# A change to a kernel

A Trainium2 kernel in raw Bass. Each change is traced through the code before it is run; then its result is given, and at the end why.

## The inputs

From the reference program:

~~~python
D_MODEL = 1024
BATCH = 1
SEQ = 512
DEPTH = 1
CHUNK = 64
EPS = 1e-6
POOL_WINDOWS = (2, 4, 8, 16)
POOL_WIDTH = D_MODEL
POOL_GROUP = POOL_WIDTH // len(POOL_WINDOWS)
LRU_WIDTH = D_MODEL
LRU_BLOCKS = 16
LRU_BLOCK = LRU_WIDTH // LRU_BLOCKS
CONV_WIDTH = 4
LRU_C = 8.0
SB_HEADS = 8
SB_HEAD_DIM = 128
SB_WIDTH = SB_HEADS * SB_HEAD_DIM
Q_BLOCK = 128
N_BRANCH = 3
IN_COLS = POOL_WIDTH + LRU_WIDTH + 3 * SB_WIDTH + N_BRANCH * D_MODEL
D_FF = ((8 * D_MODEL + 3 * 256 - 1) // (3 * 256)) * 256
DEPTH_2 = 2
ROPE_THETA = 10000.0
NORM_EPS = 1e-6
F32 = jnp.float32
SSM_HEAD_DIM = 64
SSM_HEADS = D_MODEL // SSM_HEAD_DIM
SSM_INNER = SSM_HEADS * SSM_HEAD_DIM
SSM_STATE = 128
SSM_GROUPS = 2
SSM_CONV_CH = SSM_INNER + 2 * SSM_GROUPS * SSM_STATE
DIFF_HEAD_DIM = 64
DIFF_HEADS = D_MODEL // (2 * DIFF_HEAD_DIM)
DIFF_WIDTH = DIFF_HEADS * 2 * DIFF_HEAD_DIM
EVEN_SIZES = (SSM_INNER, SSM_CONV_CH, SSM_HEADS, DIFF_WIDTH, DIFF_WIDTH, DIFF_WIDTH)
S5_WIDTH = D_MODEL // 2
def setup_inputs(seed=0):
    out = dict(first_inputs(seed))
    for name, value in second_inputs(seed + 1).items():
        if name != "x":
            out[name + "_2"] = value
    return out
def setup_inputs(seed=0):
    import zlib
    import numpy as np
    out = dict(_drawn_inputs(seed))
    spreads = {}
    factors = {'norm_mix': 2.905,
     'b_gate': 8.0,
     'b_rg': 8.0,
     'b_ig': 8.0,
     'q_norm': 8.0,
     'k_norm': 8.0,
     'norm_ffn': 3.538,
     'norm_mix_2': 6.0,
     'ev_conv_b_2': 21.839,
     'ev_d_skip_2': 200.0,
     'ev_gate_norm_2': 32.447,
     'ev_subln_2': 36.679,
     'od_lam_re_2': 64.0,
     'od_lam_im_2': 42.28,
     'od_log_step_2': 49.848,
     'od_b_re_2': 60.496,
     'od_b_im_2': 56.696,
     'od_c_re_2': 59.36,
     'od_c_im_2': 57.288,
     'od_d_skip_2': 49.288,
     'od_b_glu_2': 200.0,
     'od_q_norm_2': 47.436,
     'od_kv_norm_2': 47.797,
     'norm_ffn_2': 7.887,
     'norm_final_2': 191.746}
    for name, (base, spread) in spreads.items():
        noise = np.random.default_rng([zlib.crc32(name.encode()), seed]).standard_normal(out[name].shape)
        drawn = base * np.exp(spread * noise) if base else spread * noise
        out[name] = jnp.asarray(drawn.astype(out[name].dtype))
    for name, factor in factors.items():
        out[name] = (out[name] * factor).astype(out[name].dtype)
    return out
~~~

## The kernel

This version passes the check below. Parts that the changes do not touch are left out, as marked.

~~~python
from contextlib import ExitStack
from itertools import chain
import numpy as np
import concourse.bass as bass
from concourse import mybir
F32 = mybir.dt.float32
F32R = mybir.dt.float32r
I32 = mybir.dt.int32
ALU = mybir.AluOpType
ACT = mybir.ActivationFunctionType
AX = mybir.AxisListType
P = 128
S = 512
D = 1024
KT = D // P
# ... lines 16 to 22 left out
NS = 5
# ... lines 24 to 59 left out
    + tiles_of("od_in") + tiles_of("uq") + tiles_of("uk") + tiles_of("uv") + tiles_of("glu")
# ... lines 61 to 83 left out
def last_panel(name, t=-1):
    return PARTS[name, t % STAGE[name][0]][-1][0]
# ... lines 86 to 100 left out
TAPS = 4
CH = S // TAPS
# ... lines 103 to 127 left out
TWO_PI = 2.0 * np.pi
ONE_TURN = float(np.nextafter(np.float32(TWO_PI), np.float32(0)))
# ... lines 130 to 132 left out
MAGIC = 1.5 * 2.0**23
# ... lines 134 to 172 left out
        self.eng, self.sem, self.count = eng, sem, 0
# ... lines 174 to 178 left out
    for _ in range(n):
# ... lines 180 to 194 left out
def build(nc, xt, weights, vectors, late, consts, masks, w_gates, positions, out):
    ctx = ExitStack()
    with ctx:
        def sb(name, shape, dt=F32):
            return ctx.enter_context(nc.sbuf_tensor(name, shape, dt))
        def sem(name):
            return ctx.enter_context(nc.semaphore(name))
        X = sb("X", [P, KT, S])
# ... lines 203 to 209 left out
        T = sb("T", [P, 4, S])
        ACC = sb("ACC", [P, S])[:]
        SQ = sb("SQ", [P, S])[:]
        R = sb("R", [P, S])[:]
        small = sb("small", [P, 256])
        cols = sb("cols", [P, 24])
        RT = cols[:, 0:4]
# ... lines 217 to 226 left out
        ps = ctx.enter_context(nc.psum_tensor("ps", [P, 8, S], F32))
        def vec(name, i=0, n=1):
            at = VCOL[name][0] + i
            return V_[:, at:at + n]
        def con(name, rows=slice(0, P)):
            at, n = CCOL[name]
            return C_[rows, at:at + n]
        def mask(name):
            at, n = MCOL[name]
            return CR[:, at:at + n]
# ... lines 237 to 244 left out
        def area(at, *shape):
            n = int(np.prod(shape))
            assert at + n <= ARENA, (at, n)
            return shaped(A[:, at:at + n], shape)
# ... lines 249 to 253 left out
        def parts_at(hi, lo, step_hi=S, step_lo=S):
# ... lines 255 to 258 left out
        VN = area(8192, 2, ST, S)
# ... lines 260 to 267 left out
        SQH = [area(XC_AT, S), area(XC_AT + S, S)]
# ... lines 269 to 285 left out
        XDT = area(XDT_AT, ST, D)
        TRI = [0, 512, 896, 1152, 1280]
        GM = area(GM_AT, 2, TRI[4])
        CS = area(CS_AT, TRI[4])
# ... lines 290 to 296 left out
        VD = [area(at + 4 * S, ST, 2 * P) for at in QV_AT]
        COS, SIN = area(27648, S), area(28160, S)
        POS, ANG, ANG2 = area(24576, S), area(25088, S), area(25600, S)
        EX = area(18432, 4, S)
# ... lines 301 to 305 left out
        OD = area(0, 10, S)
        GS = area(0, 4, S)
        UU = area(5120, 16, CH)
        DIRECT = area(7168, 16, TAPS, 32)
        BW_AT = 9216
        BW = area(BW_AT, 2, 16, P)
# ... lines 312 to 317 stand in the diff
        RQ = area(19968, S)
        LATE_ = area(22528, NL)
        QR = area(22528, 2, S)
        BB = area(24240, 2, 16, TAPS, 16)
# ... lines 322 to 328 stand in the diff
        YC = parts_at(13312, 13312 + 2048)
        YD = parts_at(5120, 7168)
        def h_tile(i):
            return H32[:, i // 8, i % 8, :]
        def four(t):
            return t.rearrange("p (q k) -> p q k", q=4)
        def by_tap(t):
# ... lines 336 to 348 stand in the diff
            at = LCOL[name][0] + i
            return LATE_[:, at:at + n]
        DTN = small[:, 64:128].rearrange("p (t h) -> p t h", t=ST)
# ... lines 352 to 359 stand in the diff
        w_hi_ready = [sem(f"w_hi_ready{i}") for i in range(NS)]
        w_ready = [sem(f"w_ready{i}") for i in range(NS)]
        gemm_done = sem("gemm_done")
        bank_free = [sem(f"bank_free{i}") for i in range(5)]
        v_own, a_own = sem("v_own"), sem("a_own")
# ... lines 365 to 370 left out
        s_small, s_od = sem("small_ready"), sem("od_ready")
# ... lines 372 to 393 left out
        s_ang, s_sin = sem("angles_ready"), sem("sines_ready")
        s_qc, s_vd, s_rot, s_rotf, s_roped = (sem("qk_copied"), sem("v_copied"), sem("rotated"), sem("rotated_read"),
                                              sem("roped"))
        s_sc, s_mx, s_ex, s_pn, s_tr, s_pt, s_dv, s_osq, s_os, s_orms, s_or, s_osp, s_og, s_yb = (
# ... lines 398 to 400 left out
        s_s5p, s_s5a, s_s5t, s_s5w, s_bu, s_buf, s_tab, s_tabx, s_hs, s_ys, s_s5z = (
            sem("s5_params"), sem("s5_params_act"), sem("s5_turned"), sem("s5_in_weights"), sem("bu_ready"),
            sem("bu_read"), sem("table_angles"), sem("tables_ready"), sem("scans_ready"), sem("s5_out_ready"),
            sem("s5_zeroed"))
        s_s5b, s_s5c, s_tapped, s_direct, s_hre, s_him = (
# ... lines 406 to 412 stand in the diff
        block = ctx.enter_context(nc.Block())
        def r(ap):
# ... lines 415 to 437 left out
        def _(sp):
            def panel(p):
                if p >= NS:
                    sp.wait_ge(gemm_done, p - NS + 1)
                src = weights[PSTART[p]:PSTART[p] + P * PSIZE[p]].rearrange("(p c) -> p c", p=P)
                sp.dma_start(w_raw[:, p % NS, 0:PSIZE[p]], src).then_inc(w_loaded[p % NS], 16)
# ... lines 444 to 476 stand in the diff
            sp.wait_ge(s_out, 16 * KT)
        @block.gpsimd
        def _(pool):
            state = {"lo": 0}
            def lo_to(end):
                for p in range(state["lo"], min(end, PANELS)):
                    n = PSIZE[p] // 2
                    pool.wait_ge(w_hi_ready[p % NS], p // NS + 1)
                    for c in (slice(0, n), slice(n, 2 * n)):
                        sub = nc.gpsimd.tensor_tensor(w_lo[:, p % NS, c], w_raw[:, p % NS, c],
                                                      w_hi[:, p % NS, c].bitcast(F32), ALU.subtract)
                    sub.then_inc(w_ready[p % NS], 1)
                state["lo"] = max(state["lo"], end)
            lo_to(last_panel("down2") + 3)
            pool.wait_ge(gemm_done, last_panel("down2") + 1)
            for at, n in ((BW_AT, 4096), (13312, 5120)):
# ... lines 493 to 508 stand in the diff
                    pool.wait_ge(s_ys, s - 1)
                h_im = S5H[s % 2][1]
                nc.gpsimd.tensor_tensor(h_im, g_re, sn, ALU.mult)
                nc.gpsimd.tensor_tensor(S5T[1], g_im, cs, ALU.mult).then_inc(s_him, 1)
# ... lines 513 to 516 left out
        def _(pe):
            mm_ = nc.tensor.matmul
            def units(tile, x, arrive=None):
# ... lines 520 to 523 left out
                for p, k0, n in PARTS[tile]:
                    pe.wait_ge(w_ready[p % NS], p // NS + 1)
                    for k in range(k0, k0 + n):
# ... lines 527 to 532 left out
                        mm = mm_(ps[:, bank, :], r(wl), xh, start=False, stop=(k == kt - 1))
                        if k == k0 + n - 1:
                            mm.then_inc(gemm_done, 1)
                        yield
            def token_units(tile, x):
                kt = PARTS[tile][-1][1] + PARTS[tile][-1][2]
                for bank, use in USE[tile]:
                    if use:
                        pe.wait_ge(bank_free[bank], use)
                for q in range(ST):
                    o = ps[:, USE[tile][q // 2][0], 256 * (q % 2):256 * (q % 2) + 256]
                    for p, k0, n in PARTS[tile]:
                        pe.wait_ge(w_ready[p % NS], p // NS + 1)
                        for k in range(k0, k0 + n):
                            c = slice(256 * (k - k0), 256 * (k - k0) + 256)
                            wh, wl = w_hi[:, p % NS, c], w_lo[:, p % NS, c]
                            xh, xl = r(x[0](k)[:, P * q:P * q + P]), r(x[1](k)[:, P * q:P * q + P])
                            mm_(o, xh, r(wh), start=(k == 0), stop=False)
                            mm_(o, xh, r(wl), start=False, stop=False)
                            mm = mm_(o, xl, r(wh), start=False, stop=(k == kt - 1))
                            if q == ST - 1 and k == k0 + n - 1:
                                mm.then_inc(gemm_done, 1)
                            if k % 2:
                                yield
            def tile(name, t, x, arrive=None):
                for _ in units((name, t), x, arrive):
                    pass
# ... lines 560 to 562 left out
            def norm_cols(n, bank=6):
                pe.wait_ge(s_acc, NORM[n] + 1)
                for b in range(ST):
                    mm = mm_(ps[:, bank, b:b + 1], ACC[:, P * b:P * b + P], con("ones")[:, 0:1], start=True, stop=True)
                mm.then_inc(s_ncol, 1)
            def norm_spread(n, bank=7, rt=RT):
# ... lines 569 to 571 left out
                for b in range(ST):
                    mm = mm_(ps[:, bank, P * b:P * b + P], rt[:, b:b + 1].to_broadcast([P, P]), con("ident"),
                             start=True, stop=True)
                mm.then_inc(s_nspread, 1)
            def head_sums(i):
# ... lines 577 to 581 left out
                mm.then_inc(s_hnmm, 1)
            def head_spread(i):
# ... lines 584 to 590 left out
                mm.then_inc(s_hnb, 1)
# ... lines 592 to 825 left out
            def value_sums(head):
# ... lines 827 to 835 left out
                mm.then_inc(s_dv, 1)
            def square_sum(head):
# ... lines 838 to 841 left out
                mm.then_inc(s_os, 1)
            def root_spread(head):
# ... lines 844 to 847 left out
                mm.then_inc(s_osp, 1)
            def attend_diff(fill):
                scores(0)
                for c in range(32):
# ... lines 852 to 860 left out
                    for kb in range(i + 1):
                        mm = nc.tensor.transpose(ps[:, 6, P * kb:P * kb + P], EX[:, 2 * (c % 2), P * kb:P * kb + P],
                                                 con("ident"))
                    mm.then_inc(s_tr, 1)
# ... lines 865 to 890 left out
            tile("od_in", 2, HX)
            norm_spread("mix3")
            for t in (3, 4, 5):
                tile("od_in", t, HX)
            pe.wait_ge(s_s5b, 1)
            pe.wait_ge(s_s5c, 1)
            skip = LCOL["skip"][0]
            mm_(ps[:, 4, :], con("ident", slice(96, 128)), LATE_[96:128, skip:skip + S], start=True, stop=False)
            for t in range(16):
                for c in range(2):
                    mm = mm_(ps[:, 4, 32 * t:32 * t + 32], BW[:, c, t, :], C0[:, c, t, :], start=False,
                             stop=(t == 15 and c == 1))
            mm.then_inc(s_tapped, 1)
            def turn_b(b):
# ... lines 905 to 908 left out
                for q in range(4):
                    n = 4 * b + q
                    mm = nc.tensor.transpose(ps[:, 5 - b % 2, P * q:P * q + P], BW[:, n // 16, n % 16, :], con("ident"))
                mm.then_inc(s_s5t, 1)
            tile("od_in", 6, HX)
            for b in range(4):
                turn_b(b)
            tile("od_in", 7, HX)
# ... lines 917 to 919 left out
            tile("od_in", 8, HX)
            norm_spread("cq")
            tile("od_in", 9, HX)
            norm_cols("ckv")
            norm_spread("ckv")
# ... lines 925 to 931 stand in the diff
                                 UU[:, 4 * s + q, :], start=True, stop=True)
                mm.then_inc(s_bu, 1)
            def outputs_of(s):
                h_re, h_im = S5H[s % 2]
                if s:
                    pe.wait_ge(s_gelu, s)
                pe.wait_ge(s_hre, s + 1)
                pe.wait_ge(s_him, 2 * s + 2)
                for q in range(4):
# ... lines 941 to 943 left out
                    mm = mm_(ps[:, 2, at + 1:at + CH], CW[:, 1, t, :], h_im[:, at:at + CH - 1], start=False, stop=True)
                mm.then_inc(s_ys, 1)
            def rotate_mla(i):
                if i:
                    pe.wait_ge(s_rotf, 16 + i)
                    pe.wait_ge(s_qc, 16 + i)
                else:
# ... lines 951 to 956 stand in the diff
            inputs_of(0)
# ... lines 958 to 961 left out
            for t in range(3):
                tile("uq", t, QC)
            pe.wait_ge(s_s5c, 2)
# ... lines 965 to 1002 stand in the diff
                        mm = mm_(ps[64 * a:64 * a + 64, 3, P * kb:S], VM[:, kb, 64 * h:64 * h + 64],
                                 probs_mla(pair, a)[:, kb, P * kb:S], start=(kb == 0), stop=(kb == 3))
                mm.then_inc(s_dv, 1)
            def fill_mla():
                pe.wait_ge(s_yg, 4)
                for t in range(4):
                    yield from units(("glu", t), YG)
                pe.wait_ge(s_yc, 4)
                for t in range(8):
                    yield from units(("out3a", t), YC)
            for b in range(2):
# ... lines 1014 to 1019 stand in the diff
                pair, i = divmod(s, 4)
                n = MLA_FILL[s]
# ... lines 1022 to 1027 stand in the diff
                    pe.wait_ge(s_pt, 32 + s)
                for a in range(2):
                    for kb in range(i + 1):
                        mm = nc.tensor.transpose(ps[:, 6 + a, P * kb:P * kb + P], T[:, 2 * (s % 2) + a, P * kb:P * kb + P],
                                                 con("ident"))
                mm.then_inc(s_tr, 1)
# ... lines 1034 to 1044 left out
        def _(act):
# ... lines 1046 to 1048 left out
            def hi_to(end):
                for p in range(state["hi"], min(end, PANELS)):
                    act.wait_ge(w_loaded[p % NS], 16 * (p // NS + 1))
                    nc.scalar.copy(w_hi[:, p % NS, 0:PSIZE[p]], w_raw[:, p % NS, 0:PSIZE[p]]
                                   ).then_inc(w_hi_ready[p % NS], 1)
                state["hi"] = max(state["hi"], end)
            def finished(name, t):
                hi_to(last_panel(name, t) + 4)
                act.wait_ge(gemm_done, last_panel(name, t) + 1)
# ... lines 1058 to 1064 left out
            def root(n, bank=6):
                act.wait_ge(s_ncol, NORM[n] + 1)
                A_(ROOT, ps[:, bank, 0:4], ACT.Sqrt, bias=con("eps"), scale=1.0 / NORMS[NORM[n]][2]).then_inc(s_root, 1)
            def x_squares(name, n):
                for t in range(8):
                    hi_to(last_panel(name, t) + 4)
# ... lines 1071 to 1083 stand in the diff
            act.wait_ge(s_con, 16)
            def copy_qk(half, t):
                name = ("qk_a", "qk_b")[half]
                i, (bank, _) = 8 * half + t, USE[name, t][0]
# ... lines 1088 to 1091 left out
            def copy_rows(tile, dst, ready, rms=True):
                for q in range(ST):
                    bank = USE[tile][q // 2][0]
                    link(A_(dst(q), ps[:, bank, 256 * (q % 2):256 * (q % 2) + 256], ACT.Copy,
                            scale=RT[:, q:q + 1] if rms else 1.0))
                    if q % 2:
                        act.sem_inc(bank_free[bank], 1)
                act.sem_inc(ready, 1)
# ... lines 1100 to 1106 left out
            A_(HS, small[:, 96:128], ACT.Sqrt, bias=con("eps"), scale=1.0 / P).then_inc(s_hnrms, 1)
# ... lines 1108 to 1111 left out
            def log_terms(c):
# ... lines 1113 to 1118 left out
                A_(t, t, ACT.Ln, bias=1.0).then_inc(s_l, 1)
            def attend(half, beside):
# ... lines 1121 to 1124 left out
                for c in range(first, end):
# ... lines 1126 to 1133 left out
                    A_(WT[:, TRIK[j]:TRIK[j] + w], T[:, 2 + c % 2, 0:w], ACT.Exp).then_inc(s_w, 1)
            def beside_a(s):
# ... lines 1136 to 1142 left out
                if s == 12:
                    act.wait_ge(s_hnq, 2)
                    A_(HS, small[:, 96:128], ACT.Sqrt, bias=con("eps"), scale=1.0 / P).then_inc(s_hnrms, 1)
# ... lines 1146 to 1158 left out
            def gate_sigmoid(i, t):
# ... lines 1160 to 1162 left out
                A_(T[:, q, :], T[:, q, :], ACT.Sigmoid, bias=vec("b_gate", 8 * i + t)).then_inc(s_sig, 1)
                hi_to(last_panel(f"gate{i}", t) + 5)
            def lru_acts(j):
# ... lines 1166 to 1179 left out
                for t, q in pair:
                    A_(T[:, 2 + q, :], T[:, 2 + q, :], ACT.Sqrt, scale=-1.0).then_inc(s_lsq, 1)
# ... lines 1182 to 1257 left out
            for s in range(32):
# ... lines 1259 to 1262 left out
                for a in range(2):
                    act.wait_ge(s_seg, 2 * s + a + 1)
                    A_(T[:, 2 * (s % 2) + a, 0:w], ps[:, 4 + a, 0:w], ACT.Exp,
                       bias=CN[:, i, 2 * pair + a:2 * pair + a + 1]).then_inc(s_e, 1)
# ... lines 1267 to 1276 left out
            def exponentials(c):
# ... lines 1278 to 1281 left out
                for a in range(2):
                    b = 50 + 4 * (c % 2) + a
                    link(A_(EX[:, 2 * (c % 2) + a, 0:w], ps[:, 4 + a, 0:w], ACT.Exp,
                            scale=0.125, bias=small[:, b:b + 1], accum_out=small[:, b + 2:b + 3]))
                    act.sem_inc(s_ex, 1)
# ... lines 1287 to 1296 left out
            def head_root(head):
                act.wait_ge(s_os, head + 1)
                A_(cols[:, 12:16], ps[:, 7, 0:4], ACT.Sqrt, bias=con("eps"), scale=1.0 / P).then_inc(s_orms, 1)
# ... lines 1300 to 1320 left out
            def s5_scales(j):
# ... lines 1322 to 1325 left out
                if j == 4:
                    act.wait_ge(s_s5p, 1)
                    link(A_(s5[:, 1], s5[:, 1], ACT.Exp))
                    link(A_(s5[:, 3], s5[:, 2], ACT.Sin))
                    link(A_(s5[:, 4], s5[:, 2], ACT.Sin, scale=0.5))
                    act.sem_inc(s_s5a, 1)
            ffn(2, "mix3", s5_scales)
# ... lines 1333 to 1354 stand in the diff
                for c, name in enumerate(("c_re", "c_im")):
                    spread = A_(C0[rows, c, :, 16 * half:16 * half + 16], col(name)[rows], ACT.Copy, scale=(1.0, -1.0)[c])
            spread.then_inc(s_s5c, 1)
            for half in range(2):
                rows = slice(64 * half, 64 * half + 64)
                for c in range(2):
# ... lines 1361 to 1371 stand in the diff
            for t in range(4, 7):
# ... lines 1373 to 1382 stand in the diff
                hi_to(last_panel("od_in", t) + 4)
                act.wait_ge(s_od, t + 1)
# ... lines 1385 to 1391 stand in the diff
                finished(name, t)
                dst = KN[:, t, :] if name == "uk" else QR[:, t, :] if t < 2 else QN[:, t - 2, :]
                link(nc.scalar.copy(dst, ps[:, bank, :]))
                act.sem_inc(bank_free[bank], 1)
                if name == "uq" and t < 2:
                    act.sem_inc(s_qc, 1)
                hi_to(last_panel(name, t) + 5)
# ... lines 1399 to 1424 stand in the diff
                act.wait_ge(s_mx, 32 + s + 1)
                if s >= 2:
# ... lines 1427 to 1433 stand in the diff
                for name, t in DONE_MLA.get(s, []):
                    hi_to(last_panel(name, t) + 5)
                    if name == "glu":
                        bank = USE[name, t][0][0]
# ... lines 1438 to 1444 stand in the diff
            for s in range(16):
                pair, i = divmod(s, 4)
# ... lines 1447 to 1452 stand in the diff
                for a in range(2):
                    copied = nc.scalar.copy(probs_mla(pair, a)[:, 0:i + 1, P * i:P * i + P],
# ... lines 1455 to 1461 left out
        def _(dve):
# ... lines 1463 to 1468 left out
            def split(dst, k, src, s):
                hi, lo = dst[0](k), dst[1](k)
                link(v.tensor_copy(hi, src))
                link(v.tensor_tensor(lo, src, hi.bitcast(F32), ALU.subtract))
                dve.sem_inc(s, 1)
            def scaled(dst, k, src, gain, s):
                hi, lo = dst[0](k), dst[1](k)
                link(v.tensor_scalar(hi, src, gain, None, ALU.mult))
                link(v.scalar_tensor_tensor(lo, src, gain, hi.bitcast(F32), ALU.mult, ALU.subtract))
                dve.sem_inc(s, 1)
            def add_square(n, k):
                dve.wait_ge(s_sq, SQ_BASE[n] + k + 1)
                link(v.tensor_tensor(ACC, ACC, SQ, ALU.add))
                dve.sem_inc(s_sqadd, 1)
                if k == NORMS[NORM[n]][1] - 1:
                    dve.sem_inc(s_acc, 1)
# ... lines 1485 to 1521 left out
            def log1p(out_, e, t, t2):
                for _ in log1p_steps(out_, e, t, t2):
# ... lines 1524 to 1533 stand in the diff
            log1p(small[:, 16:24], small[:, 8:16], small[:, 32:40], small[:, 40:48])
            link(v.tensor_scalar(small[:, 0:8], vec("lru_lambda", 0, 8), -1.0, 0.0, ALU.mult, ALU.max))
# ... lines 1536 to 1569 left out
            def keep(c):
# ... lines 1571 to 1582 left out
                v.tensor_tensor(sp_[:, 0:P], sp_[:, 0:P], con("causal01"), ALU.mult).then_inc(s_sp, 1)
# ... lines 1584 to 1901 left out
            for c in range(32):
# ... lines 1903 to 1906 left out
                dve.wait_ge(s_ex, 2 * c + 2)
# ... lines 1908 to 2002 left out
            def od(t):
                scaled_out("od_in", t, OD[:, t, :])
                dve.sem_inc(s_od, 1)
# ... lines 2006 to 2019 stand in the diff
                link(v.tensor_copy(hi, src))
                link(v.tensor_tensor(lo, src, hi.bitcast(F32), ALU.subtract))
# ... lines 2022 to 2025 left out
            for half in range(2):
                rows = slice(64 * half, 64 * half + 64)
                for c in range(2):
                    link(v.tensor_copy(BW[rows, c].rearrange("p t (j h n) -> p t j h n", j=TAPS, h=2)[:, :, :, half, :],
                                       BB[rows, c]))
            dve.sem_inc(s_s5b, 1)
            od_taps(2)
# ... lines 2033 to 2040 stand in the diff
            dve.wait_ge(s_tapped, 1)
            def tapped(rows):
                return ps[rows, 4, :].rearrange("p (t c) -> p t c", t=16)
            link(v.tensor_copy(DIRECT[:, :, 3, :], tapped(slice(0, P))))
            for i in range(3):
                for j in range(i + 1):
                    lag = 3 - i + j
                    link(v.tensor_copy(DIRECT[32 * j:32 * j + 32, :, i, :], tapped(slice(32 * lag, 32 * lag + 32))))
            dve.sem_inc(s_direct, 1)
            od(6)
# ... lines 2051 to 2056 stand in the diff
            copy_rms("cq", RQ)
            add_square("ckv", 1)
# ... lines 2059 to 2065 left out
            def rope_mla(i):
# ... lines 2067 to 2070 left out
                dve.sem_inc(s_rotf, 1)
# ... lines 2072 to 2074 left out
            def recurrence(s):
# ... lines 2076 to 2097 left out
                link(v.tensor_tensor(h_re, g_re, cs_, ALU.mult))
                link(v.tensor_tensor(tmp, g_im, sn_, ALU.mult))
# ... lines 2100 to 2115 stand in the diff
                split_gelu(m)
            def mla_maxima(s):
# ... lines 2118 to 2124 stand in the diff
                split(YD, pair, ps[:, 3, :], s_ym)
# ... lines 2126 to 2137 stand in the diff
                link(v.tensor_tensor(X[:, t, :], X[:, t, :], ps[:, bank, :], ALU.add))
                dve.sem_inc(bank_free[bank], 1)
# ... lines 2140 to 2149 left out
            for s in range(16):
# ... lines 2151 to 2153 left out
                dve.wait_ge(s_ex, 64 + 2 * s + 2)
# ... lines 2155 to 2173 left out
def pack(inputs):
# ... lines 2175 to 2183 left out
    uq = f["od_w_uq_2"][0].reshape(384, 8, 96)
    uq_nope, uq_rope = uq[:, :, :64].reshape(384, 512), uq[:, :, 64:].reshape(384, 256)
    ukv = f["od_w_ukv_2"][0].reshape(256, 8, 128)
    uk = np.ascontiguousarray(ukv[:, :, :64]).reshape(256, 512)
    uv = np.ascontiguousarray(ukv[:, :, 64:]).reshape(256, 512)
# ... lines 2189 to 2239 left out
        "b_glu": tiles(f["od_b_glu_2"]), "od_q_norm": tiles(f["od_q_norm_2"]),
# ... lines 2241 to 2253 left out
        "time": np.tile(np.arange(0, S, TAPS, dtype=np.float32), (P, 1)), "skip": skip.reshape(P, 512),
# ... lines 2255 to 2280 left out
~~~

## The check

Each version is built for the chip and then run in the instruction-level simulator with its race detector on. The run must end, and the outputs must be finite and agree with the reference within bounds. A version can fail by a data race, a semaphore race, a deadlock, NaN or inf, wrong values, a read of memory that it has not written, or a refusal by the build. The simulator fills memory that was never written with NaN and refuses most reads of bytes that still belong to an earlier tile. The race detector takes semaphore waits and drains, with what follows from them, as order. Queue order serves between TensorE's matmuls and transposes, except in the row-tile case below; on another engine it does not order a compute instruction's write after an earlier compute instruction's read, whatever the distance. It also counts as data races, when nothing orders them, two engines on one PSUM bank and 32-partition quadrant, reads included; two matmuls from different row tiles of one tiling mode into one bank and quadrant; and two Pool instructions in which different Q7 cores both read or both write the same 16 partitions, the cores being counted from each operand's start partition. A wait on an engine's compute instruction covers its earlier compute instructions. Most reads of SBUF or PSUM bytes last written under another tensor's name are refused, padding included.

## Change 1, to the kernel above

~~~diff
--- before.py
+++ after.py
@@ -312,6 +312,8 @@
         CW = area(13312, 2, 16, P)
         C0 = area(17408, 2, 16, 32)
         SG = [area(17408, S), area(17920, S)]
+        POWERS = area(28336, 21, 16)
+        HALF_B = POWERS[:, 16, 0:4]
         KN = area(18432, 4, S)
         COSM, SINM = area(20480, S), area(20992, S)
         POSM, ANGM, ANGM2 = area(21504, S), area(22016, S), area(19968, S)
@@ -322,7 +324,6 @@
         CC = area(26288, 2, 16, TAPS, 16)
         QN = area(24240, 4, S)
         VM = area(26288, ST, S)
-        POWERS = area(28336, 21, 16)
         QC = (lambda k: rounded(18432 + S * k)), (lambda k: rounded(S * (4 + k)))
         KC = (lambda k: rounded(21504 + S * k)), (lambda k: rounded(S * (7 + k)))
         YG = parts_at(BW_AT, BW_AT + 2048)
@@ -336,13 +337,15 @@
             return t.rearrange("p (i k) -> p k i", i=TAPS)
         def in_time(t):
             return t.rearrange("p (k i) -> p k i", i=TAPS)
-        TURN, WHOLE = T[:, 2, :], T[:, 3, :]
-        SINES = [[T[:, 0, :], T[:, 1, :]]] + [[h_tile(2 * i), h_tile(2 * i + 1)] for i in range(3)]
+        TURNS = [area(26288 + S * s, S) for s in range(4)]
+        WHOLES = [area(24240 + S * s, S) for s in range(4)]
+        SINES = [[T[:, 0, :], T[:, 1, :]], [T[:, 2, :], T[:, 3, :]], [h_tile(0), h_tile(1)], [h_tile(2), h_tile(3)]]
         S5X = [h_tile(6), h_tile(7)]
         S5G = [h_tile(8), h_tile(9)]
         S5H = [[h_tile(10 + 2 * i), h_tile(11 + 2 * i)] for i in range(2)]
         S5T = [h_tile(14), h_tile(15)]
         S5_BANKS = (4, 6)
+        MLA_BANKS = (4, 5, 2)
         def probs_mla(pair, a):
             return H32[:, pair % 2, 4 * a:4 * a + 4, :]
         def lvec(name, i=0, n=1):
@@ -352,8 +355,7 @@
         CN = small[:, 128:192].rearrange("p (t h) -> p t h", t=ST)
         HS = small[:, 64:96]
         s5 = small[:, 64:256].rearrange("p (a b) -> p a b", a=12)
-        s_moved = [sem(f"quarter_moved{i}") for i in range(4)]
-        X_MOVED, U_MOVED, GELU_MOVED = 16, 16 + 256, 16 + 512
+        s_xin = [sem(f"x_loaded{i}") for i in range(4)]
         s_vec, s_con, s_msk, s_late, s_gw, s_pos = (sem("vectors_loaded"), sem("consts_loaded"), sem("masks_loaded"), sem("late_loaded"),
                                              sem("gate_w_loaded"), sem("positions_loaded"))
         w_loaded = [sem(f"w_loaded{i}") for i in range(NS)]
@@ -406,7 +408,7 @@
             sem("b_spread"), sem("c_spread"), sem("taps_ready"), sem("direct_ready"), sem("states_re_ready"),
             sem("states_im_ready"))
         s_yc = sem("y_s5_ready")
-        s_turn, s_whole, s_gelu = sem("turns_ready"), sem("whole_turns_ready"), sem("gelu_ready")
+        s_turn, s_gelu, s_regrouped, s_gs = sem("turns_ready"), sem("gelu_ready"), sem("s5_regrouped"), sem("s5_copied")
         s_yg, s_gsig, s_ym, s_mq = sem("glu_in_ready"), sem("glu_gate_ready"), sem("y_odd_ready"), sem("latents_ready")
         s_vm = sem("v_mla_ready")
         s_fin, s_out = sem("final_ready"), sem("out_stored")
@@ -444,33 +446,15 @@
             def x_part(i):
                 sp.dma_start(X[:, 2 * i:2 * i + 2, :],
                              xt[2 * P * i:2 * P * i + 2 * P, :].rearrange("(k p) s -> p k s", p=P)
-                             ).then_inc(s_moved[i], 16)
+                             ).then_inc(s_xin[i], 16)
+            panel(0)
             x_part(0)
-            panel(0)
             panel(1)
             x_part(1)
             x_part(2)
             x_part(3)
-            def u_by_tap(m):
-                sp.wait_ge(s_od, m + 1)
-                for q in range(4):
-                    for j in range(TAPS):
-                        sp.dma_start(UU[32 * j:32 * j + 32, 4 * m + q, :], OD[32 * q:32 * q + 32, m, CH * j:CH * j + CH]
-                                     ).then_inc(s_moved[m], 16)
-            def gelu_by_channel(m):
-                sp.wait_ge(s_gelu, m + 1)
-                for q in range(4):
-                    for i in range(TAPS):
-                        sp.dma_start(GS[32 * q:32 * q + 32, m, CH * i:CH * i + CH], UU[32 * i:32 * i + 32, 4 * m + q, :]
-                                     ).then_inc(s_moved[m], 16)
-            gelu_after = (("uq", 2), ("uq", 5), ("uk", 3), ("uv", 1))
             for p in range(2, PANELS):
                 panel(p)
-                for m in range(4):
-                    if p == last_panel("od_in", m) + NS:
-                        u_by_tap(m)
-                    if p == last_panel(*gelu_after[m]) + NS:
-                        gelu_by_channel(m)
             for k in range(KT):
                 sp.wait_ge(s_fin, k + 1)
                 sp.dma_start(out[P * k:P * k + P, :], area(S * k, S)).then_inc(s_out, 16)
@@ -493,16 +477,9 @@
                 nc.gpsimd.memset(A[:, at:at + n], 0.0).then_inc(s_s5z, 1)
                 lo_to(state["lo"] + 1)
             nc.gpsimd.memset(A[:, 7168:7168 + 2048], 0.0).then_inc(s_s5z, 1)
-            lo_to(last_panel("od_in", 4))
-            def fractions(s):
-                pool.wait_ge(s_whole, s + 1)
-                nc.gpsimd.tensor_tensor(TURN, TURN, WHOLE, ALU.subtract).then_inc(s_tab, 1)
-            fractions(0)
             lo_to(last_panel("od_in") + 3)
             for s in range(4):
                 (sn, cs), (g_re, g_im) = SINES[s], S5G
-                if s < 3:
-                    fractions(s + 1)
                 lo_to(last_panel(("uq", "uq", "uk", "uv")[s], (1, 4, 2, 1)[s]) + 3)
                 pool.wait_ge(s_hs, s + 1)
                 if s >= 2:
@@ -925,7 +902,7 @@
             def inputs_of(s):
                 if s >= 2:
                     pe.wait_ge(s_buf, s - 1)
-                pe.wait_ge(s_moved[s], U_MOVED)
+                pe.wait_ge(s_od, s + 1)
                 for c in range(2):
                     for q in range(4):
                         mm = mm_(ps[:, S5_BANKS[s % 2] + c, CH * q:CH * q + CH], BW[:, c, 4 * s + q, :],
@@ -951,6 +928,17 @@
                     pe.wait_ge(s_od, 10)
                 mm_(ps[:, 3, :], con("rot32"), QR[:, i - 1, :] if i else OD[:, 9, :], start=True, stop=True
                     ).then_inc(s_rot, 1)
+            def regroup(m):
+                pe.wait_ge(s_gelu, m + 1)
+                if m:
+                    pe.wait_ge(s_gs, m)
+                else:
+                    pe.wait_ge(s_rotf, 16 + 3)
+                for i in range(TAPS):
+                    for q in range(4):
+                        mm = mm_(ps[32 * q:32 * q + 32, 3, CH * i:CH * i + CH], con("ident")[:, 32 * i:32 * i + 32],
+                                 UU[:, 4 * m + q, :], start=True, stop=True)
+                mm.then_inc(s_regrouped, 1)
             for b in range(4):
                 pe.wait_ge(bank_free[b], uses_through(b, "od_in"))
             pe.wait_ge(s_s5w, 8)
@@ -965,38 +953,48 @@
             outputs_of(0)
             inputs_of(2)
             rotate_mla(1)
-            for t in range(3, 6):
-                tile("uq", t, QC)
+            tile("uq", 3, QC)
+            tile("uq", 4, QC)
             rotate_mla(2)
+            tile("uq", 5, QC)
             outputs_of(1)
             inputs_of(3)
             pe.wait_ge(s_mq, 5)
-            for t in range(4):
-                tile("uk", t, KC)
+            tile("uk", 0, KC)
+            tile("uk", 1, KC)
+            regroup(0)
+            tile("uk", 2, KC)
+            tile("uk", 3, KC)
             outputs_of(2)
-            for i in range(2):
-                for _ in token_units(("uv", i), KC):
-                    pass
+            for _ in token_units(("uv", 0), KC):
+                pass
+            regroup(1)
+            for _ in token_units(("uv", 1), KC):
+                pass
             outputs_of(3)
+            regroup(2)
             def mla_scores(s):
                 pair, i = divmod(s, 4)
                 w = P * i + P
+                banks = [MLA_BANKS[(2 * s + a) % 3] for a in range(2)]
                 if s:
-                    pe.wait_ge(s_ex, 64 + 2 * s)
+                    pe.wait_ge(s_ex, 64 + 2 * s - 1)
                 for a in range(2):
                     rows = slice(64 * a, 64 * a + 64)
-                    mm_(ps[:, 4 + a, 0:w], QN[rows, pair, P * i:P * i + P], KN[rows, pair, 0:w], start=True, stop=False)
+                    mm_(ps[:, banks[a], 0:w], QN[rows, pair, P * i:P * i + P], KN[rows, pair, 0:w], start=True, stop=False)
                 for a in range(2):
                     h = 2 * pair + a
                     rows = slice(32 * (h % 4), 32 * (h % 4) + 32)
-                    mm_(ps[:, 4 + a, 0:w], QR[rows, h // 4, P * i:P * i + P], OD[rows, 9, 0:w], start=False, stop=False)
+                    mm_(ps[:, banks[a], 0:w], QR[rows, h // 4, P * i:P * i + P], OD[rows, 9, 0:w], start=False, stop=False)
                 for a in range(2):
-                    mm_(ps[:, 4 + a, P * i:w], mask("ident"), mask("neg_chunk"), start=False, stop=True
+                    mm_(ps[:, banks[a], P * i:w], mask("ident"), mask("neg_chunk"), start=False, stop=True
                         ).then_inc(s_sc, 1)
             def mla_values(pair):
                 pe.wait_ge(s_pt, 32 + 4 * pair + 4)
                 if pair:
                     pe.wait_ge(s_og, 8 + pair)
+                else:
+                    pe.wait_ge(s_gs, 4)
                 for kb in range(4):
                     for a in range(2):
                         h = 2 * pair + a
@@ -1014,6 +1012,7 @@
                 pe.wait_ge(bank_free[b], uses_through(b, "uv"))
             pe.wait_ge(s_vm, 2)
             pe.wait_ge(s_roped, 16 + 3)
+            pe.wait_ge(s_gelu, 4)
             fill = fill_mla()
             mla_scores(0)
             for s in range(16):
@@ -1022,6 +1021,8 @@
                 run(fill, n // 2)
                 if s + 1 < 16:
                     mla_scores(s + 1)
+                if s == 0:
+                    regroup(3)
                 run(fill, n - n // 2)
                 pe.wait_ge(s_pn, 32 + s + 1)
                 if s:
@@ -1071,13 +1072,14 @@
                     act.wait_ge(s_x, X_BASE[name] + t + 1)
                     square(n, t, X[:, t, :])
             act.dma_start(V_[:], vectors).then_inc(s_vec, 16)
+            hi_to(2)
             act.dma_start(C_[:], consts).then_inc(s_con, 16)
             act.dma_start(MASKS32, masks).then_inc(s_msk, 16)
-            hi_to(2)
             for k in range(KT):
-                act.wait_ge(s_moved[k // 2], X_MOVED)
+                act.wait_ge(s_xin[k // 2], 16)
                 square("mix", k, X[:, k, :])
-            hi_to(4)
+                if k == 1:
+                    hi_to(NS)
             act.wait_ge(s_vec, 16)
             link(A_(small[:, 0:8], vec("lru_lambda", 0, 8), ACT.Abs))
             A_(small[:, 8:16], small[:, 0:8], ACT.Exp, scale=-1.0).then_inc(s_small, 1)
@@ -1333,22 +1335,16 @@
             act.dma_start(POSM.bitcast(I32), positions.to_broadcast([P, S])).then_inc(s_pos, 16)
             hi_to(last_panel("od_in", 1) + 4)
             root("mix3")
-            def turns(s):
-                for q in range(4):
-                    turn = A_(TURN[:, CH * q:CH * q + CH], lvec("time", 0, CH), ACT.Copy,
-                              scale=s5[:, 2, 4 * s + q:4 * s + q + 1])
-                turn.then_inc(s_turn, 1)
             def sines(s):
                 sn, cs = SINES[s]
                 act.wait_ge(s_tab, s + 1)
-                A_(sn, TURN, ACT.Sin, scale=ONE_TURN)
-                link(A_(cs, TURN, ACT.Sin, scale=ONE_TURN / 2))
+                A_(sn, TURNS[s], ACT.Sin, scale=ONE_TURN)
+                link(A_(cs, TURNS[s], ACT.Sin, scale=ONE_TURN / 2))
                 link(A_(cs, cs, ACT.Square))
                 A_(cs, cs, ACT.Identity, scale=-2.0, bias=con("ones")[:, 0:1]).then_inc(s_tabx, 1)
             def col(name):
                 return lvec(name, 0, 256).rearrange("p (t c) -> p t c", t=16)
             act.wait_ge(s_s5p, 2)
-            turns(0)
             act.wait_ge(s_s5z, 2)
             for half in range(2):
                 rows = slice(64 * half, 64 * half + 64)
@@ -1361,11 +1357,12 @@
                     spread = nc.scalar.copy(CW[rows, c].rearrange("p t (i h n) -> p t i h n", i=TAPS, h=2)[:, :, :, half, :],
                                             CC[rows, c])
             spread.then_inc(s_s5c, 1)
+            act.wait_ge(s_s5c, 2)
+            for t in range(16):
+                turn = A_(TURNS[t // 4][:, CH * (t % 4):CH * (t % 4) + CH], lvec("time", 0, CH), ACT.Copy,
+                          scale=s5[:, 2, t:t + 1])
+            turn.then_inc(s_turn, 1)
             hi_to(last_panel("od_in", 4) + 4)
-            act.wait_ge(s_ang, 2)
-            link(A_(SINM, ANGM, ACT.Sin))
-            A_(COSM, ANGM, ACT.Sin, scale=0.5).then_inc(s_sin, 1)
-            sines(0)
             def copy_b(b):
                 act.wait_ge(s_s5t, b + 1)
                 nc.scalar.copy(A[:, BW_AT + 512 * b:BW_AT + 512 * b + 512], ps[:, 5 - b % 2, :]).then_inc(s_s5w, 1)
@@ -1373,10 +1370,16 @@
                 hi_to(last_panel("od_in", t) + 4)
                 act.wait_ge(s_od, t + 1)
                 square("cq", t - 4, OD[:, t, :])
+            hi_to(last_panel("od_in", 6) + 5)
+            act.wait_ge(s_ang, 2)
+            link(A_(SINM, ANGM, ACT.Sin))
+            A_(COSM, ANGM, ACT.Sin, scale=0.5).then_inc(s_sin, 1)
+            sines(0)
             for b in range(4):
                 copy_b(b)
             hi_to(last_panel("od_in", 7) + 4)
             root("cq")
+            sines(1)
             for b in range(4, 8):
                 copy_b(b)
             for t in range(7, 9):
@@ -1385,7 +1388,6 @@
                 square("ckv", t - 7, OD[:, t, :])
             hi_to(last_panel("od_in", 9) + 4)
             root("ckv")
-            turns(1)
             hi_to(last_panel("od_in") + 5)
             def latent(name, t):
                 bank = USE[name, t][0][0]
@@ -1399,26 +1401,34 @@
             def gelu(s):
                 act.wait_ge(s_ys, s + 1)
                 A_(UU[:, 4 * s:4 * s + 4, :], four(ps[:, 2, :]), ACT.Gelu_apprx_tanh).then_inc(s_gelu, 1)
+            def halve(m):
+                act.wait_ge(s_regrouped, m + 1)
+                A_(in_time(GS[:, m, :]), by_tap(ps[:, 3, :]), ACT.Copy, scale=0.5).then_inc(s_gs, 1)
+            def values(i):
+                finished("uv", i)
+                copy_rows(("uv", i), lambda q: VM[:, q, 256 * i:256 * i + 256], s_vm, False)
             act.wait_ge(gemm_done, last_panel("od_in") + 1)
-            sines(1)
-            turns(2)
+            sines(2)
             latent("uq", 0)
+            sines(3)
             latent("uq", 1)
-            sines(2)
-            turns(3)
             latent("uq", 2)
-            sines(3)
             gelu(0)
             for t in range(3, 6):
                 latent("uq", t)
             gelu(1)
-            for t in range(4):
-                latent("uk", t)
+            latent("uk", 0)
+            latent("uk", 1)
+            halve(0)
+            latent("uk", 2)
+            latent("uk", 3)
             gelu(2)
-            for i in range(2):
-                finished("uv", i)
-                copy_rows(("uv", i), lambda q: VM[:, q, 256 * i:256 * i + 256], s_vm, False)
+            values(0)
+            halve(1)
+            values(1)
             gelu(3)
+            halve(2)
+            nc.scalar.preload_act_table_set("exp_and_others")
             hi_to(last_panel("uv") + 5)
             def mla_exponentials(s):
                 w = P * (s % 4) + P
@@ -1427,7 +1437,7 @@
                     act.wait_ge(s_tr, 32 + s - 1)
                 for a in range(2):
                     b = 50 + 4 * (s % 2) + a
-                    link(A_(T[:, 2 * (s % 2) + a, 0:w], ps[:, 4 + a, 0:w], ACT.Exp, scale=96.0 ** -0.5,
+                    link(A_(T[:, 2 * (s % 2) + a, 0:w], ps[:, MLA_BANKS[(2 * s + a) % 3], 0:w], ACT.Exp, scale=96.0 ** -0.5,
                             bias=small[:, b:b + 1], accum_out=small[:, b + 2:b + 3]))
                     act.sem_inc(s_ex, 1)
             def beside_mla(s):
@@ -1438,7 +1448,7 @@
                         finished(name, t)
                         if t >= 2:
                             act.wait_ge(s_yc, t - 1)
-                        link(A_(SG[t % 2], ps[:, bank, :], ACT.Sigmoid, bias=vec("b_glu", t)))
+                        link(A_(SG[t % 2], ps[:, bank, :], ACT.Tanh, scale=0.5, bias=HALF_B[:, t:t + 1]))
                         act.sem_inc(bank_free[bank], 1)
                         act.sem_inc(s_gsig, 1)
             mla_exponentials(0)
@@ -1447,6 +1457,8 @@
                 beside_mla(s - 1)
                 if s + 1 < 16:
                     mla_exponentials(s + 1)
+                if s == 0:
+                    halve(3)
                 act.wait_ge(s_tr, 32 + s + 1)
                 if pair >= 2 and i == 0:
                     act.wait_ge(s_dv, 8 + pair - 1)
@@ -1524,10 +1536,10 @@
                     pass
             dve.wait_ge(s_vec, 16)
             for k in range(KT):
-                dve.wait_ge(s_moved[k // 2], X_MOVED)
+                dve.wait_ge(s_xin[k // 2], 16)
                 scaled(HX, k, X[:, k, :], vec("norm_mix", k), s_h)
-                if k:
-                    add_square("mix", k)
+            for k in range(1, KT):
+                add_square("mix", k)
             link(v.memset(UP[:, :, 0:PAD], 0.0))
             link(v.memset(U[:, :, 0:PAD], 0.0))
             dve.wait_ge(s_small, 1)
@@ -2006,14 +2018,18 @@
             def od_taps(t):
                 done("od_in", t)
                 bank = bank_of("od_in", t)
-                link(v.tensor_tensor(OD[:, t, :].rearrange("p (j k) -> p j k", j=TAPS),
-                                     ps[:, bank, :].rearrange("p (k j) -> p j k", j=TAPS),
-                                     R.rearrange("p (k j) -> p j k", j=TAPS), ALU.mult))
+                for q in range(4):
+                    rows = slice(32 * q, 32 * q + 32)
+                    for j in range(TAPS):
+                        move = v.tensor_tensor(UU[32 * j:32 * j + 32, 4 * t + q, :],
+                                               ps[rows, bank, :].rearrange("p (k j) -> p j k", j=TAPS)[:, j, :],
+                                               R[rows, :].rearrange("p (k j) -> p j k", j=TAPS)[:, j, :], ALU.mult)
+                link(move)
                 dve.sem_inc(bank_free[bank], 1)
                 dve.sem_inc(s_od, 1)
-            def whole(s):
-                dve.wait_ge(s_turn, s + 1)
-                v.tensor_scalar(WHOLE, TURN, MAGIC, MAGIC, ALU.add, ALU.subtract).then_inc(s_whole, 1)
+            def fractions(s):
+                link(v.tensor_scalar(WHOLES[s], TURNS[s], MAGIC, MAGIC, ALU.add, ALU.subtract))
+                v.tensor_tensor(TURNS[s], TURNS[s], WHOLES[s], ALU.subtract).then_inc(s_tab, 1)
             def latents(dst, k, src, gain, root):
                 hi, lo = dst[0](k), dst[1](k)
                 link(v.scalar_tensor_tensor(src, src, gain, root, ALU.mult, ALU.mult))
@@ -2033,8 +2049,10 @@
             angles(POSM, con("freq32"), ANGM, ANGM2, 32)
             dve.sem_inc(s_ang, 1)
             od_taps(3)
-            whole(0)
+            dve.wait_ge(s_turn, 1)
+            fractions(0)
             od(4)
+            fractions(1)
             od(5)
             add_square("cq", 1)
             dve.wait_ge(s_s5z, 3)
@@ -2051,6 +2069,9 @@
             add_square("cq", 2)
             dve.wait_ge(s_sin, 2)
             cosine(COSM)
+            fractions(2)
+            fractions(3)
+            link(v.tensor_scalar(HALF_B, vec("b_glu", 0, 4), 0.5, None, ALU.mult))
             od(7)
             rms("cq")
             od(8)
@@ -2100,16 +2121,10 @@
                 link(v.tensor_tensor(h_re, h_re, tmp, ALU.subtract))
                 dve.sem_inc(s_hre, 1)
             def split_gelu(m):
-                dve.wait_ge(s_moved[m], GELU_MOVED)
-                hi, lo = YG[0](m), YG[1](m)
-                link(v.tensor_copy(in_time(hi), by_tap(GS[:, m, :])))
-                link(v.tensor_tensor(in_time(lo), by_tap(GS[:, m, :]), in_time(hi.bitcast(F32)), ALU.subtract))
-                dve.sem_inc(s_yg, 1)
-            whole(1)
+                dve.wait_ge(s_gs, m + 1)
+                scaled(YG, m, GS[:, m, :], 2.0, s_yg)
             for s in range(4):
                 recurrence(s)
-                if s < 2:
-                    whole(s + 2)
                 if s < 3:
                     rope_mla(s)
             for m in range(3):
@@ -2118,7 +2133,8 @@
                 b = 50 + 4 * (s % 2)
                 for a in range(2):
                     dve.wait_ge(s_sc, 64 + 2 * s + a + 1)
-                    link(v.tensor_reduce(small[:, b + a:b + a + 1], ps[:, 4 + a, 0:P * (s % 4) + P], AX.X, ALU.max))
+                    link(v.tensor_reduce(small[:, b + a:b + a + 1], ps[:, MLA_BANKS[(2 * s + a) % 3], 0:P * (s % 4) + P],
+                                         AX.X, ALU.max))
                 v.tensor_scalar(small[:, b:b + 2], small[:, b:b + 2], -96.0 ** -0.5, None, ALU.mult).then_inc(s_mx, 1)
             def mla_tile(pair):
                 dve.wait_ge(s_dv, 8 + pair + 1)
@@ -2126,12 +2142,8 @@
                 dve.sem_inc(s_og, 1)
             def glu_out(t):
                 dve.wait_ge(s_gsig, t + 1)
-                gs = by_tap(GS[:, t, :])
-                link(v.tensor_tensor(gs, gs, in_time(SG[t % 2]), ALU.mult))
-                hi, lo = YC[0](t), YC[1](t)
-                link(v.tensor_copy(in_time(hi), gs))
-                link(v.tensor_tensor(in_time(lo), gs, in_time(hi.bitcast(F32)), ALU.subtract))
-                dve.sem_inc(s_yc, 1)
+                link(v.scalar_tensor_tensor(GS[:, t, :], SG[t % 2], 1.0, GS[:, t, :], ALU.add, ALU.mult))
+                split(YC, t, GS[:, t, :], s_yc)
             def add_s5(t):
                 done("out3a", t)
                 bank = bank_of("out3a", t)
~~~

### Trace

1. Hunks in order.
 - POWERS moves up; HALF_B is POWERS[:, 16, 0:4], columns 28592 to 28596.
 - TURNS (26288 to 28336) and WHOLES (24240 to 26288) replace TURN/WHOLE. SINES[1] becomes T[2], T[3]; SINES[2], SINES[3] become h_tile 0 to 3. MLA_BANKS = (4, 5, 2).
 - s_moved and s_whole go; s_xin, s_regrouped and s_gs come.
 - SP: panel(0) goes first, and the u_by_tap and gelu_by_channel DMAs are removed.
 - Pool: fractions removed.
 - PE: inputs_of waits s_od; regroup(m) added on bank 3; rotate_mla(2) moves before uq 5; scores rotate over three banks.
 - ACT: start order, all turns at once, sines moved, halve, a table preload, Tanh for Sigmoid.
 - DVE: squares after the scalings, od_taps writes UU, fractions, HALF_B, split_gelu, glu_out.

2. Start. DVE scales all eight k, waiting only on s_xin, then runs add_square(1..7). If ACT's next square waits for the SQ reader, it waits on DVE, and DVE's scalings need nothing from ACT. ACT's `hi_to(NS)` at k == 1 needs panels 2 to 4, which SP issues with no gemm_done wait (p < NS). No cycle.

3. od_taps layout. The old path gave UU[32j+c, 4m+q, k] = OD[32q+c, m, 128j+k], which is ps[32q+c, 4k+j] times R. The new path reads `(k j) -> p j k` at j from rows 32q and writes rows 32j: the same element. For t=0, q=3, j=2 it reads partitions 96..127 and writes UU[64:96, 3, :]. Operands: one PSUM and one SBUF input, both starting at 32q, so the Trainium skill's hang over two SBUF inputs in different quadrants cannot apply. DVE already copies PSUM rows 32·lag to rows 32·j for DIRECT. `link(move)` stands before both increments and `inputs_of` waits s_od s+1. UU (5120 to 7168) does not meet OD (0 to 5120), DIRECT or BW.

4. TURNS over CC. ACT's last CC copy increments s_s5c, and `act.wait_ge(s_s5c, 2)` precedes the first turn, so the reads printed are done. POWERS starts at 28336, where TURNS ends. The scale column s5[:, 2, t] is covered by s_s5p 2, and block t % 4 of tile t // 4 matches the old 4s+q.

5. WHOLES over BB. DVE's BW copies from BB are linked and precede fractions(0). Next owners: QN (24240) is written by latent("uq", 2), after sines(3) waited s_tab 4. VM (26288) is written in values(0), after linked sines and gelu(2). LATE_ from 22528: uq 0 overwrites its first 512 columns, but all turns now finish before DVE's s_turn, which leads to s_tab.

6. Sine targets. sines(1) writes T[2], T[3], no longer TURN/WHOLE. sines(2) and (3) write h_tile 0 to 3, and both follow `gemm_done, last_panel("od_in") + 1`, so PE has stopped reading any alias of H32 there. Could ACT block early? Before sines(0) it waits s_od 7, then s_ang 2; DVE reaches od(6) without s_sin. fractions(0) and (1) need only s_turn 1, which ACT posted earlier. fractions(2) and (3) follow s_sin 2, posted before sines(0). Order closes.

7. regroup. lhsT is ident[:, 32i:32i+32] with K=128 and M=32, output partitions 32q, columns 128i: UU[32i+c, 4m+q, k] goes to ps[32q+c, 128i+k], which inverts step 3. All matmuls use one full row tile; only the column tile varies, so the row-tile rule is not touched. Each matmul starts its own region and nothing accumulates; the PSUM page says start clears bits, not data. Bank 3 was rotate_mla's: regroup(0) waits s_rotf 19, rope_mla(2)'s read. Later m wait s_gs m, ACT's read. mla_values(0) waits s_gs 4.

8. Cycle through regroup(0)? It sits after uk 1 and needs rope_mla(2), after recurrence(2). By the printed code that needs inputs_of(2) and sines, both earlier. Pool's s=1 turn needs panels through last(uq,4)+2, whose slots PE has freed. ACT's halve(0) follows uk 1's latent, so the banks for uk 2 and 3 are free. uv 0, regroup(1), uv 1 matches values(0), halve(1), values(1). regroup(2) and halve(2) both follow outputs_of(3) and gelu(3). rotate_mla(2) needs rope_mla(1) and the copy of uq 1, both available by uq 4.

9. regroup(3) stands after `run(fill, n // 2)` at s=0, while fill begins with `pe.wait_ge(s_yg, 4)`, which needs halve(3). If MLA_FILL[0] were 2 or more, PE would wait for itself. MLA_FILL is left out. Likewise DVE's split_gelu(3) must stand after mla_maxima(1), since halve(3) follows mla_exponentials(1); its place is left out. Neither can be decided here. The printed part is consistent: mla_scores(1), regroup(3), then halve(3) after exponentials(1).

10. Rotating banks. s=0 takes 4,5; s=1 takes 2,4; s=2 takes 5,2; s=3 takes 4,5. s=1 waits s_ex 65: (0,0) is read, bank 4 free, while (0,1) in bank 5 stays untouched. s=2 waits 67: (0,1) and (1,0) done, so 5 and 2 are free. s=3 waits 69: (1,1) and (2,0) done. s=15 takes 4,5 and waits 93: (13,1) in 4 and (14,0) in 5 are done. Different row halves meet a bank only across that wait. Bank 2 was gelu's: `s_gelu, 4` precedes mla_scores(0). Whether glu or out3a use bank 2 lies in USE, left out; the wait over range(2) suggests two banks. The maxima slot s % 2 was last read by exponentials s−2, complete under the weaker wait.

11. Values. GS is half of gelu; YG scales it by 2. Sigmoid(x+b) = 0.5(1+tanh(0.5x+0.5b)), so (tanh+1)·GS is gelu times the gate. HALF_B is 0.5·b_glu, four tiles for width 512, linked before DVE's later increments. Whether POWERS row 16 is still needed is left out. halve's time order comes from in_time and by_tap, 4 taps by 128. The ScalarE page lists tanh in exp_and_others; the Trainium skill does not say how a builder takes the preload call.

12. Overwrites. GS (0 to 2048) lies below the lo part of QC (2048 up) and was formerly OD 0 to 3, now unwritten. YG overwrites BW after s_gs 1, which follows regroup(0), which PE issues after inputs_of(3). YD overwrites UU after s_dv 9, behind regroup(3). SG reuse still waits s_yc.

13. Weighing. No printed line gives a fault. The remaining doubts are a deadlock through fill or split_gelu(3) at s=0, then a conflict on bank 2, both resting on unseen tables. The riskiest new access is the bank-2 score of s=1, closed by `pe.wait_ge(s_gelu, 4)` together with the 2s−1 wait. A pass is forecast.

Verdict before the run: it passes the check (chance of passing: 74 in 100).

### Result

The version passed the check. It also gave the right result on a Trainium2 chip.

## Why change 1 passed

A near version failed with a data race:

~~~text
PsumBankConflict: PSUM bank conflict (core 0): DVE READ(ps) and the earlier Activation READ(ps) both use PSUM bank 3, partitions 0-31, and nothing orders them: the earlier instruction is Activation instruction #994 and engine DVE is only synchronized with Activation instructions through #991.
Prior Instruction I-17237 : ACT Activation wait:S[s5_regrouped]>=1 out=[dt.float32@A_set:[[28672, 128], [1, 512]]] in=[dt.float32@ps_set+1536:[[4096, 128], [1, 128], [128, 4]], 0, 0.5, 0] func=ActivationFunctionType.Copy  update:S[s5_copied]++1
[cut]
~~~

From that version to this one:

~~~diff
--- before.py
+++ after.py
@@ -932,5 +932,4 @@
                 pe.wait_ge(s_gelu, m + 1)
                 if m:
-                    pe.wait_ge(s_yg, m)
                     pe.wait_ge(s_gs, m)
                 else:
@@ -996,5 +995,4 @@
                     pe.wait_ge(s_og, 8 + pair)
                 else:
-                    pe.wait_ge(s_yg, 4)
                     pe.wait_ge(s_gs, 4)
                 for kb in range(4):
@@ -2124,9 +2122,6 @@
                 dve.sem_inc(s_hre, 1)
             def split_gelu(m):
-                dve.wait_ge(s_regrouped, m + 1)
-                hi, lo = YG[0](m), YG[1](m)
-                link(v.tensor_copy(in_time(hi), by_tap(ps[:, 3, :])))
-                link(v.tensor_tensor(in_time(lo), by_tap(ps[:, 3, :]), in_time(hi.bitcast(F32)), ALU.subtract))
-                dve.sem_inc(s_yg, 1)
+                dve.wait_ge(s_gs, m + 1)
+                scaled(YG, m, GS[:, m, :], 2.0, s_yg)
             for s in range(4):
                 recurrence(s)
@@ -2148,5 +2143,4 @@
             def glu_out(t):
                 dve.wait_ge(s_gsig, t + 1)
-                dve.wait_ge(s_gs, t + 1)
                 link(v.scalar_tensor_tensor(GS[:, t, :], SG[t % 2], 1.0, GS[:, t, :], ALU.add, ALU.mult))
                 split(YC, t, GS[:, t, :], s_yc)
~~~

Bank 3 is the weak place. `regroup(m)` writes it on TensorE, and its result must reach both `GS` and `YG`. In this version one engine reads it: `halve` waits `s_regrouped`, copies bank 3 to SBUF and increments `s_gs`. DVE's `dve.wait_ge(s_gs, m + 1)` then leads to `scaled(YG, m, GS[:, m, :], 2.0, s_yg)`, which reads `GS` and its own `hi`, not bank 3. The factors 0.5 and 2.0 cancel. With one reader, `pe.wait_ge(s_gs, m)` in `regroup` and `pe.wait_ge(s_gs, 4)` in `mla_values(0)` are enough before bank 3 is written again.

The near version's `split_gelu` waited `s_regrouped`, the semaphore that `halve` also waits on, and read `ps[:, 3, :]` itself. Nothing ordered the two reads. The message names Activation instruction #994, a Copy scaled by 0.5 waiting on `s_regrouped`, against a DVE read of bank 3, partitions 0-31, with DVE synchronized only through #991. The DVE instruction is likely `v.tensor_copy(in_time(hi), by_tap(ps[:, 3, :]))`; the message does not name it.

The deciding rule comes from the check and the message: two engines on one bank and quadrant need an order, reads included. The PSUM page agrees, having measured ScalarE and VectorE reads colliding on trn2. The near version on a chip: not run.

The trace in hindsight. The forecast was right. Step 7 came nearest to the deciding point, with "Later m wait s_gs m, ACT's read", and step 11 noted that `YG` is built from `GS`. Neither asked whether DVE also reads `regroup`'s result in bank 3, which is what the near version got wrong, so that risk was checked only in part. No step's conclusion is false, but step 2 leaves out `dve.wait_ge(s_vec, 16)`: the scalings do need a load that ACT issues, which ACT issues before its first `hi_to`, so no cycle follows. The result settles the doubts in step 9: neither `run(fill, n // 2)` before `regroup(3)` nor the unseen place of `split_gelu(3)` deadlocks. It also settles the bank-2 doubt of step 10, the remaining use of `POWERS` row 16, and the acceptance of the preload call in step 11. Those parts rested on left-out lines.

To carry over. When one PSUM result feeds two engines, check whether both read the bank after the same semaphore, since two reads in one bank and quadrant also need an order; here, copying out on one engine and letting the other wait for the SBUF copy supplies it.
